# A change to a kernel

A Trainium2 kernel in raw Bass. Each change is traced through the code before it is run; then its result is given, and at the end why.

## The inputs

From the reference program:

~~~python
D_MODEL = 1024
BATCH = 1
SEQ = 256
DEPTH = 2
GRID_W = 64
CTX_LEN = 256
N_BRANCH = 3
BRANCH_W = 1024
Q_BLOCK = 128
EPS = 1e-6
ROPE_BASE = 10000.0
NEG_INF = -1e30
MLA_HEADS = 8
MLA_NOPE = 64
MLA_ROPE = 32
MLA_V = 128
MLA_Q_RANK = 384
MLA_KV_RANK = 256
DIFF_HEADS = 8
DIFF_HD = 64
DIFF_V = 2 * DIFF_HD
SWA_HEADS = 16
SWA_KV_HEADS = 4
SWA_GROUP = SWA_HEADS // SWA_KV_HEADS
SWA_HD = 64
WINDOW = 128
IN_SPLITS = (MLA_Q_RANK, MLA_KV_RANK, MLA_ROPE,
             DIFF_HEADS * 2 * DIFF_HD, DIFF_HEADS * 2 * DIFF_HD, DIFF_HEADS * DIFF_V,
             SWA_HEADS * SWA_HD, SWA_KV_HEADS * SWA_HD, SWA_KV_HEADS * SWA_HD,
             N_BRANCH * BRANCH_W, N_BRANCH * D_MODEL)
D_IN = sum(IN_SPLITS)
DEPTH_2 = 4
N_MIXERS = 3
CHUNK = 128
A_WIDTH = 2 * D_MODEL
A_GROUPS = 8
A_GROUP_DIM = A_WIDTH // A_GROUPS
HEAD_DIM = 128
B_HEADS = D_MODEL // HEAD_DIM
B_PATTERNS = ((128, 1), (512, 4), (2048, 16))
N_B_GROUPS = len(B_PATTERNS)
B_WIDTH = B_HEADS * HEAD_DIM
def setup_inputs(seed=0):
    out = dict(first_inputs(seed))
    for name, value in second_inputs(seed + 1).items():
        if name != "x":
            out[name + "_2"] = value
    return out
def setup_inputs(seed=0):
    import zlib
    import numpy as np
    out = dict(_drawn_inputs(seed))
    spreads = {}
    factors = {'b_mod': 3.304,
     'norm_g': 3.666,
     'mla_q_norm': 8.0,
     'mla_kv_norm': 8.0,
     'diff_subln': 6.383,
     'swa_sink': 8.0,
     'b_q_gain_2': 5.345,
     'b_k_gain_2': 6.35}
    for name, (base, spread) in spreads.items():
        noise = np.random.default_rng([zlib.crc32(name.encode()), seed]).standard_normal(out[name].shape)
        drawn = base * np.exp(spread * noise) if base else spread * noise
        out[name] = __import__('jax').numpy.asarray(drawn.astype(out[name].dtype))
    for name, factor in factors.items():
        out[name] = (out[name] * factor).astype(out[name].dtype)
    return out
~~~

## The kernel

This version passes the check below. Parts that the changes do not touch are left out, as marked.

~~~python
import math
from contextlib import ExitStack
import concourse.bass as bass
import numpy as np
from concourse import mybir
F32 = mybir.dt.float32
F32R = mybir.dt.float32r
ALU = mybir.AluOpType
ACT = mybir.ActivationFunctionType
AX_X = mybir.AxisListType.X
P = 128
D = 1024
KD = D // P
CTX_TILES = (0, 1)
# ... lines 15 to 29 left out
PART_SLOTS = 4
# ... lines 31 to 44 left out
SUMMED = ((0, 4), (0, 5), (1, 0), (1, 1), (1, 2), (1, 3), (1, 4), (1, 5))
# ... lines 46 to 54 left out
def summed_sides(l, j):
    return (1,) if l and j > 3 else (0, 1)
# ... lines 57 to 60 left out
    def sem(self, name):
        if name not in self.sems:
            self.sems[name] = self.ctx.enter_context(self.nc.semaphore(name))
        return self.sems[name]
    def up(self, name, key=None):
        self.count[name] = self.count.get(name, 0) + 1
        self.seen[name, key] = (name, self.count[name])
        return self.sem(name), 1
# ... lines 69 to 72 left out
    def at(self, name, key=None):
        if not self.known:
            return self.sem(name), 1
        other, value = self.known[name, key]
        if other == "emptied":
            return self.emptied(value)
        return self.sem(other), value
# ... lines 80 to 85 left out
    def filled(self, key):
        b, n = self.bank(key)
        return self.sem(f"bank{b}_filled"), n
    def emptied(self, key):
        b, n = self.bank(key)
        return self.sem(f"bank{b}_emptied"), n
    def empties(self, key):
        return self.sem(f"bank{self.bank(key)[0]}_emptied"), 1
class Unit:
    def __init__(self, kind, key, tiles, left, src, rows, col, width, **more):
        self.kind, self.key, self.tiles, self.left, self.width = kind, key, tiles, left, width
# ... lines 97 to 100 left out
        self.at = []
        self.riders = []
        self.pfirst = self.plast = None
def plan():
    steps, chunks, to_split = [], [], []
# ... lines 106 to 110 left out
    def place(u):
        u.pfirst = len(to_split)
        for n, chunk in enumerate(u.chunks):
            u.at.append(len(chunks))
            if u.kind != "mod":
                to_split.append(len(chunks))
            chunks.append(chunk)
            if u.key in CARRIERS and n % 2:
                sums, m = riding.pop(0)
                sums.at.append(len(chunks))
                u.riders.append((n, sums, m))
                chunks.append(sums.chunks[m])
        u.plast = len(to_split) - 1
# ... lines 124 to 129 stand in the diff
        steps[n] = ("gemm", steps[n][1], before)
    steps.append(("condition",))
    steps.append(("norm", 0, ALL_TILES))
    for l in (0, 1):
# ... lines 134 to 171 left out
        def finish(r):
            if r:
                gemm("z", ("z", l, r, 0), qt, ("h", l), w_in, D, OFF_Z + D * r, 512, j=0, l=l, r=r, tail=(l, r, qt))
# ... lines 175 to 182 stand in the diff
                     across=l == 0)
            if r == 2:
                steps.append(("gates", l, (0, 1) if l == 0 else (1,)))
# ... lines 186 to 192 left out
        for name, col, tiles in (("dq", OFF_DQ, qt), ("dk", OFF_DK, ALL_TILES)):
            for j in range(2):
                gemm("rope", (name, l, j), tiles, ("h", l), w_in, D, col + 512 * j, 512, j=j, name=name,
                     pool="wide" if j else "turn4")
# ... lines 197 to 225 left out
            gemm("update", ("o", l, j), qt, ("acc", l), ("w_out", l), D, 512 * j, 512, j=j, l=l, by_tile=renewing)
# ... lines 227 to 229 left out
        kind, j = i % 3, i // 3
# ... lines 231 to 278 left out
                gemm("add", ("x2", i, q), LAT_TILES, ("by",), ("b_w_out_2", j), D, 512 * q, 512, j=q, by_tile=q == 0)
# ... lines 280 to 306 left out
    return CTX_TILES if t in CTX_TILES else ALL_TILES
# ... lines 308 to 311 left out
def program(nc, dram, out, known):
    ctx = ExitStack()
    with ctx:
        S = Signals(nc, ctx, known)
        steps, chunks, to_split = plan()
        units = [s[1] for s in steps if s[0] == "gemm"]
        top = [(nc.sbuf_base + 63) // 64 * 64]
        def place(name, shape, dt=F32, at=None):
            size = 4 * int(np.prod(shape[1:]))
            where = top[0] if at is None else at
            if at is None:
                top[0] += (size + 31) // 32 * 32
            return nc.alloc_sbuf_tensor_at(name, shape, dt, offset=where)
# ... lines 325 to 343 left out
        KH = place("k_high", [P, 8, 512], F32R, at=R + K16)
# ... lines 345 to 352 left out
        KL_K = place("k_low_by_k", [P, 4, 512], F32R, at=R + K16 + K16 // 2)
# ... lines 354 to 365 left out
        XN = place("x_normed", [P, 4, D], at=R + 3 * K16)
# ... lines 367 to 376 left out
        JUNK = place("squares_junk", [P, 2, D], at=R)
        U = place("a_u", [P, 2, 2048], at=R)
        VV = place("a_v", [P, 2, 2048], at=R + K16)
        WIDEH = place("wide_high", [P, 16, 256], F32R, at=R + 2 * K16)
# ... lines 381 to 391 left out
        XC = place("c_x", [P, 2, 2048], at=R)
# ... lines 393 to 399 stand in the diff
        SMASK = place("tril", [P, 1, P])
        VCOL = place("vec_cols", [P, NVEC])
        VCOL2 = place("vec2_cols", [P, NVEC2])
        CCOL = place("cond_cols", [P, 2 * KD])
        COND = place("cond", [P, KD, 2])
        SIGC = place("cond_sigmoid", [P, KD, 2])
# ... lines 406 to 411 stand in the diff
# ... lines 412 to 421 left out
        STAT = place("stats", [P, 3, 32])
# ... lines 423 to 426 left out
        banks = [ctx.enter_context(nc.psum_tensor(f"bank{b}", [P, 512], F32)) for b in range(8)]
        POOL = {"wide": (0, 1, 2, 3), "turn": (4, 5), "out": (6, 7), "turn4": (4, 5, 6, 7), "out_turned": (6,), "back": (7,)}
        def mod_sums(l, j):
            if SUMMED.index((l, j)) % 2 == 0:
                return PTS[:, 0:1024].rearrange("p (s n) -> p s n", s=2)
            return SUMS_X if (l, j) in ((0, 5), (1, 3)) else SUMS_V
        def stage(n):
            return STG[:, 512 * (n % 4):512 * (n % 4) + 512]
# ... lines 435 to 441 left out
        def ps(key):
            return banks[S.bank(key)[0]]
# ... lines 444 to 561 left out
        def rotating(key):
            st = stage(turning_no[key])
            return st[:, 0:256], st[:, 256:512]
        def parted(u, b, lat):
# ... lines 566 to 573 stand in the diff
            if l:
                return [(rows, QH[:, h, cols], QL_LAT[:, h, :])]
            return [(rows, QH[:, h, cols], (QL_ACC if name == "dq" else QL_X)[:, h, cols])]
# ... lines 577 to 587 left out
        def _(sp):
            def rows(name, src, at, count, which):
# ... lines 590 to 607 left out
            sp.dma_start(IDENT[:, :], dram["k_ident"]).then_inc(S.sem("ident_landed"), 16)
# ... lines 609 to 617 left out
                    sp.dma_start(out[0, P * (t - 2):P * (t - 2) + P, cols], X[:, t, cols]).then_inc(S.sem("stored"), 16)
# ... lines 619 to 625 stand in the diff
                load(ROWS[at:at + count, which, :], src, "rows_landed")
            def mix_maps(l, qt):
# ... lines 628 to 633 left out
                for n, (t, h) in enumerate(todo):
                    nk = P * len(key_tiles(t))
                    p0, p1 = stage(n)[:, 0:nk], spare(n)[:, 0:nk]
                    if n + 1 < len(todo):
                        weight(n + 1, *todo[n + 1])
# ... lines 639 to 644 stand in the diff
                def spread(dst, src):
                    pool.dma_start(dst, src).then_inc(S.sem(f"rot_landed{l}"), 16)
                spread(KH[rows, 1:8, :], KH[rows, 0:1, :].to_broadcast([ROT, 7, 512]))
# ... lines 648 to 703 left out
            for t in ALL_TILES:
# ... lines 705 to 716 stand in the diff
            for t in ALL_TILES:
                x = dram["ctx"] if t in CTX_TILES else dram["x"]
# ... lines 719 to 726 stand in the diff
            load(BMASK[:, :, :], dram["k_b_mask"].rearrange("g p f -> p g f"), "b_mask_landed")
# ... lines 728 to 735 left out
            pool.wait_ge(*S.filled(("turn", "acc", 1, KD - 1)))
# ... lines 737 to 748 left out
            pool.wait_ge(S.sem("tables_landed"), 16 * 4)
        @block.tensor
        def _(pe):
# ... lines 752 to 757 left out
            def take(pool, key):
                b = POOL[pool][turns[pool] % len(POOL[pool])]
                turns[pool] += 1
                if uses[b]:
                    pe.wait_ge(*S.nth(f"bank{b}_emptied", uses[b]))
                uses[b] += 1
                S.use_bank(key, b, uses[b])
                return b
            def fills(b):
                return S.up(f"bank{b}_filled")
            def once(event):
                sem, value = event
                if (str(sem), value) not in waited:
                    waited.add((str(sem), value))
                    pe.wait_ge(sem, value)
# ... lines 773 to 833 left out
            def gemm(u, turned):
# ... lines 835 to 861 left out
                for n, (src, k0, kt, col, width) in enumerate(u.chunks):
# ... lines 863 to 881 left out
                    for t in u.tiles:
# ... lines 883 to 902 left out
                        if n == len(u.chunks) - 1:
                            mm.then_inc(*fills(b))
                            if t == u.tiles[-1]:
                                S.same("w_used", c, f"bank{b}_filled")
                        elif t == u.tiles[-1]:
# ... lines 908 to 913 stand in the diff
                last = u.width // P - 1
# ... lines 915 to 989 left out
            def turn(key, parts, pool="turn", after=()):
                for event in after:
                    once(S.at(*event))
                b = take(pool, key)
                for src, col in parts:
                    p, m = src.shape
                    mm = pe.transpose(banks[b][0:m, col:col + p], src, IDENT[0:p, 0:p])
                mm.then_inc(*fills(b))
# ... lines 998 to 1011 left out
            def modulation(l, j):
                if l or j > 3:
                    sum_up(l, j)
                elif j > 1:
                    select(l, j, "wide")
                    if j == 3:
                        for k in (6, 7):
# ... lines 1019 to 1031 stand in the diff
                b = take(pool, ("turn", "mod", l, j))
                for f in range(4):
                    mm = pe.matmul(banks[b][:, 2 * f:2 * f + 2], MODROW[0:98, P * (f % 2):P * (f % 2) + P],
                                   SEL[0:98, f // 2, :], start=True, stop=True)
                mm.then_inc(*fills(b))
# ... lines 1037 to 1041 left out
            def renewed(p):
                s, k, _, _ = side_piece(p)
# ... lines 1044 to 1065 left out
                          [(("turn", "c", l, k), [(MC[:, t, P * k:P * k + P], P * t) for t in tiles], "turn4",
                            [("c_normed", (l, part))]) for k in C_PIECES[part]])
                if part == "kv":
                    rot = slice(QR + KVR - NOPE, QR + KVR + ROT)
                    turn_late(3, [(("turn", "rot", l), [(MC[:, t, rot], P * t) for t in tiles], "turn4",
                                   [("k_rot", l)])])
            def turn_qk(u):
                width, pieces = qk_parts(u)
                for t in u.tiles:
                    once(S.at("staged", (u.key, t)))
                    st = stage(stage_no[u.key, t])
                    turn(("turn", u.key, t), [(st[:, width * n:width * n + width], P * n) for n in range(pieces)],
                         "turn4")
            def qk_ready(l, r, t, h):
                if r == 0:
                    once(S.at("q_parted", (l, items(l, 0, LAT_TILES if l else ALL_TILES).index((t, h - h % 2)))))
                    once(S.at("k_parted", (l, h // 2)))
                    once((S.sem(f"rot_landed{l}"), 16 * (6 if l else 2)))
                    return
                q, k = {1: ((("dq", l, h // 4), h % 4), (("dk", l, h // 4), h % 4)),
# ... lines 1086 to 1091 stand in the diff
                        once(S.emptied((("ukv", l, h // 2), "ctx" if kt in CTX_TILES else "lat")))
                        continue
                    once(S.emptied(({1: ("dv", l, h // 4), 2: ("sv", l)}[r], kt)))
# ... lines 1095 to 1200 left out
                                             for k in range(4 * half, 4 * half + 4)])
# ... lines 1202 to 1217 stand in the diff
# ... lines 1218 to 1221 left out
            def a_mix(i, j):
# ... lines 1223 to 1226 left out
                for t in LAT_TILES:
                    for g in range(0, 8, 2):
# ... lines 1229 to 1232 left out
                        mm.then_inc(*fills(b))
# ... lines 1234 to 1309 left out
            def c_pool(q):
# ... lines 1311 to 1313 left out
                for h in range(2):
# ... lines 1315 to 1321 left out
                    mm.then_inc(*fills(b))
            def store():
                pass
# ... lines 1325 to 1335 stand in the diff
                todo[step[0]](*step[1:])
        @block.scalar
        def _(act):
# ... lines 1339 to 1348 left out
            def link(ins):
                ins.then_inc(*S.up("scalar_step"))
                act.wait_ge(*S.nth("scalar_step", S.count["scalar_step"]))
            def prepare(upto):
                while prepared[0] < min(upto, len(to_split)):
                    n = prepared[0]
                    c = to_split[n]
                    _, _, kt, _, width = chunks[c]
                    raw, landed = landing(c)
                    act.wait_ge(*landed)
                    act.wait_ge(*S.at("w_used", to_split[n - PART_SLOTS] if n >= PART_SLOTS else last_in_part[n]))
                    nc.scalar.activation(WH[:, n % PART_SLOTS, 0:kt, 0:width], raw[:, 0:kt, 0:width],
                                         ACT.Copy).then_inc(*S.up("w_high", c))
                    prepared[0] += 1
# ... lines 1363 to 1368 left out
            def gemm(u, turned):
# ... lines 1370 to 1380 left out
                if u.key == ("o", 0, 1):
                    renew(u)
# ... lines 1383 to 1389 stand in the diff
                    if turned:
# ... lines 1391 to 1398 left out
            def rotate(u):
                blocks = u.width // P
                scale = q_scale(u) or 1.0
                for b in range(blocks + 1):
                    if b < blocks:
                        key = (u.key, b)
                        n = turning_no[key]
                        swapped, _ = rotating(key)
                        act.wait_ge(*S.filled(key))
                        if u.tiles[0] in CTX_TILES:
                            for rows, hi, _ in parted(u, b, False):
                                nc.scalar.activation(hi, ps(key)[rows, 0:256], ACT.Copy, scale=scale)
                        if n >= 4:
# ... lines 1412 to 1426 stand in the diff
                    act.wait_ge(*S.filled(("turn",) + mods[-1]))
                mods.append(key)
                nc.scalar.copy(MODROW[0:98, :], ps((key, 0))[0:98, 0:256]).then_inc(*S.empties((key, 0)))
# ... lines 1430 to 1679 left out
                    high(("turn", "rot", l), KH[NOPE:MQ, 0, :], ps(("turn", "rot", l))[NOPE:MQ, :])
            def turn_qk(u):
                for n in range(len(u.tiles)):
                    turn_piece(u, n)
            def turn_piece(u, n):
                width, pieces = qk_parts(u)
                for t in u.tiles[n:n + 1]:
# ... lines 1687 to 1691 left out
                    cols = slice(P * t, P * t + P)
                    j = u.more["j"]
# ... lines 1694 to 1699 stand in the diff
                ring = 4 if r == 1 else 6
# ... lines 1701 to 1794 left out
            def gates(l, kinds):
                for s in kinds:
                    for j in range(2):
                        key = ("gate", l, s, j)
                        act.wait_ge(*S.filled(key))
                        nc.scalar.copy(gate(l, s, j), halves(ps(key)[:, :])).then_inc(*S.empties(key))
            def final_norm():
                act.wait_ge(*S.at("variance", "final"))
# ... lines 1803 to 1810 stand in the diff
                    act.wait_ge(*S.filled(key))
                    nc.scalar.copy(WST[:, 4 * h:4 * h + 4, :],
# ... lines 1813 to 1818 left out
            def turn_wide(i, q):
                for h in range(2):
                    k = 4 * q + 2 * h
                    key = ("turn", "wide", i, k // 2)
                    if i == 2:
                        act.wait_ge(*S.filled(key))
                        for n in range(2):
                            col = VEC2["c_scale"] + k + n
                            last = nc.scalar.activation(WIDEH[:, k + n, :], ps(key)[:, 256 * n:256 * n + 256],
                                                        ACT.Identity, scale=VCOL2[:, col:col + 1])
                        last.then_inc(*S.up("turned_high", key))
# ... lines 1830 to 1866 left out
            def store():
                pass
            by_key = {u.key: u for u in units}
# ... lines 1870 to 1880 stand in the diff
                todo[step[0]](*step[1:])
        @block.vector
        def _(dve):
# ... lines 1884 to 1886 left out
            by_key = {u.key: u for u in units}
            modulated = set()
            carried = {sums.at[m] - 1: (sums.at[m], sums, m) for u in units for _, sums, m in u.riders}
            def link(ins):
                ins.then_inc(*S.up("vector_step"))
                dve.wait_ge(*S.nth("vector_step", S.count["vector_step"]))
            def prepare(upto):
                while prepared[0] < min(upto, len(to_split)):
                    c = to_split[prepared[0]]
                    _, _, kt, _, width = chunks[c]
                    dve.wait_ge(*S.at("w_high", c))
                    s = prepared[0] % PART_SLOTS
                    raw, _ = landing(c)
                    if prepared[0] < PART_SLOTS:
                        dve.wait_ge(*S.at("w_used", last_in_part[PART_SLOTS + prepared[0]]))
                    v.tensor_tensor(WL[:, s, 0:kt, 0:width], raw[:, 0:kt, 0:width],
                                    WH[:, s, 0:kt, 0:width].bitcast(F32), ALU.subtract).then_inc(*S.up("w_low", c))
                    prepared[0] += 1
                    if c in carried:
                        add_modulation(*carried[c])
            def add_modulation(c, sums, m):
# ... lines 1908 to 1910 left out
                if m == 0:
                    dve.wait_ge(*S.at("cond"))
                    for r in (0, 1):
# ... lines 1914 to 1920 stand in the diff
                    for s in sides:
                        part, scale = mod_sums(l, j)[:, s, :], COND[:, k, s:s + 1]
                        if k == 0:
                            ins = v.tensor_scalar(part, raw[:, kk, :], scale, None, ALU.mult)
                        else:
                            dve.wait_ge(*S.at("mod_step", (l, j, s, k - 1)))
                            ins = v.scalar_tensor_tensor(out=part, in0=raw[:, kk, :], scalar=scale, in1=part,
# ... lines 1928 to 1932 left out
            def low(key, dst, src, hi, scale=None):
                dve.wait_ge(*S.at("turned_high", key))
                if scale is None:
                    ins = v.tensor_tensor(dst, src, hi.bitcast(F32), ALU.subtract)
                else:
                    ins = v.scalar_tensor_tensor(out=dst, in0=src, scalar=scale, in1=hi.bitcast(F32),
                                                 op0=ALU.mult, op1=ALU.subtract)
                ins.then_inc(*S.empties(key))
            def gemm(u, turned):
# ... lines 1942 to 1947 left out
                if u.key == ("o", 0, 1):
                    renew(u)
# ... lines 1950 to 1956 stand in the diff
# ... lines 1957 to 1961 left out
# ... lines 1962 to 1994 stand in the diff
                    kind = u.kind
                    j = u.more.get("j")
                    cols = slice(512 * j, 512 * j + 512) if j is not None else None
                    if kind == "mla_kv":
                        if t == "keys":
                            l = u.more["l"]
                            dve.wait_ge(*S.at("turned_high", key))
                            for m in range(2):
                                h = 2 * j + m
                                lo = mla_k_low(l, h, slice(0, NOPE), 512)
                                hi, k_all = KH[0:NOPE, h, :], src[NOPE * m:NOPE * m + NOPE, :]
                                if l and h > 3:
                                    hi, k_all = halves(hi), halves(k_all)
                                ins = v.tensor_tensor(lo, k_all, hi.bitcast(F32), ALU.subtract)
# ... lines 2009 to 2134 left out
                v.tensor_tensor(gain, gain, VCOL[:, VEC["final_norm"]:VEC["final_norm"] + KD],
                                ALU.mult).then_inc(*S.up("final_gain"))
            def condition():
# ... lines 2138 to 2141 left out
                for half in range(2):
                    ins = v.tensor_tensor(SEL[:, half, :], IDENT[:, 32 * half:32 * half + 2],
# ... lines 2144 to 2148 left out
            def lambda_sums():
                dve.wait_ge(S.sem("small_landed"), 16 * 10)
                dve.wait_ge(S.sem("tables_landed"), 16 * 4)
                link(v.tensor_tensor(LAMP[:, :, :, :], LAMV[:, :, 0::2, :], LAMV[:, :, 1::2, :], ALU.mult))
                v.tensor_reduce(LAMS[:, :, :], LAMP[:, :, :, :], AX_X, ALU.add).then_inc(*S.up("lam_sums"))
# ... lines 2154 to 2163 left out
            def modulation(l, j):
# ... lines 2165 to 2178 stand in the diff
                        a = VEC["norm_g"] + 4 * half
                        g = VCOL[:, a:a + 4].unsqueeze(2).to_broadcast([P, 4, 2])
                        v.scalar_tensor_tensor(out=HA[:, 0, 4 * half:4 * half + 4, :],
                                               in0=MODV[:, 0, KD + 4 * half:KD + 4 * half + 4, :], scalar=1.0, in1=g,
                                               op0=ALU.add, op1=ALU.mult).then_inc(*S.up("h_affine", (0, half)))
                if l and all((l, q) in modulated for q in range(4)) and ("h", l) not in modulated:
                    modulated.add(("h", l))
                    g = VCOL[:, VEC["norm_g"] + KD * l:VEC["norm_g"] + KD * l + KD].unsqueeze(2).to_broadcast([P, KD, 2])
                    v.scalar_tensor_tensor(out=HA[:, l, :, :], in0=MODV[:, l, KD:2 * KD, :], scalar=1.0, in1=g,
                                           op0=ALU.add, op1=ALU.mult).then_inc(*S.up("h_affine", l))
            def deviation(l, tiles):
# ... lines 2190 to 2193 left out
                v.tensor_scalar(STAT[:, 1, a:b], STAT[:, 0, a:b], 1.0 / D, EPS, ALU.mult,
                                ALU.add).then_inc(*S.up("variance", l))
# ... lines 2196 to 2456 left out
            def turn_y(l, r, qt):
                a = P * qt[0]
                for k in range(KD):
# ... lines 2460 to 2463 left out
                    low(key, YL[:, k, a:512], ps(key)[:, a:512], YH[:, k, a:512],
                        scale=VCOL[:, col:col + 1] if r == 1 else None)
            def turn_acc(l, qt, half):
# ... lines 2467 to 2469 left out
                for k in range(4 * half, 4 * half + 4):
                    key = ("turn", "acc", l, k)
                    if l == 0:
                        dve.wait_ge(*S.at("turned_high", key))
                        v.tensor_tensor(AL[:, k, :], ACC_T[:, k, :], AH_G[:, k, :].bitcast(F32),
                                        ALU.subtract).then_inc(*S.up("acc_split", k))
                        continue
# ... lines 2477 to 2490 stand in the diff
                dve.wait_ge(S.sem("b_mask_landed"), 16 * 8)
                for q in range(KD // 2):
# ... lines 2493 to 2501 left out
            def mask_spatial(i):
# ... lines 2503 to 2605 left out
            def store():
                pass
# ... lines 2608 to 2618 stand in the diff
                todo[step[0]](*step[1:])
# ... lines 2620 to 2667 left out
    _, known = built(None)
    nc, _ = built(known)
    r = _run(nc, [arrays], core_ids=[0])
    return r.results[0]["out_0_dram"]
~~~

## The check

Each version is built for the chip and then run in the instruction-level simulator with its race detector on. The run must end, and the outputs must be finite and agree with the reference within bounds. A version can fail by a data race, a semaphore race, a deadlock, NaN or inf, wrong values, a read of memory that it has not written, or a refusal by the build. The simulator fills memory that was never written with NaN and refuses most reads of bytes that still belong to an earlier tile.

## Change 1, to the kernel above

~~~diff
--- before.py
+++ after.py
@@ -124,6 +124,8 @@
         steps.append(("gemm", u, None))
         if u.riders and u.riders[-1][2] == len(u.riders[-1][1].chunks) - 1:
             steps.append(("modulation",) + u.riders[-1][1].key[1:])
+        if u.kind == "rope":
+            steps.append(("rotate", u))
         return u
     def with_turn(before):
         n = max(n for n, step in enumerate(steps) if step[0] == "gemm")
@@ -175,8 +177,6 @@
             gemm("z", ("z", l, r, 1), qt, ("h", l), w_in, D, OFF_Z + D * r + 512, 512, j=1, l=l, r=r,
                  tail=None if r else (l, r, qt))
             for j in range(2):
-                if r == 2 and j == 1:
-                    steps.append(("gate_diagonals", l, (0, 1) if l == 0 else (1,)))
                 if j == 1:
                     steps.append(("turn_y", l, r, qt))
                 gemm("gm", ("gm", l, r, j), qt, ("h", l), w_in, D, OFF_GM + D * r + 512 * j, 512, j=j,
@@ -393,7 +393,6 @@
         YC = place("c_y", [P, 2, 2048], at=R + K16)
         MT = place("c_pool_matrix", [P, 4, 384], at=R + 4 * K16)
         IDENT = place("ident", [P, P])
-        ONES = place("ones", [P, P])
         CSH = place("rope_hd", [P, 2, 256])
         CSM = place("rope_mla", [P, 2, 2, 32])
         CSB = place("rope_b", [P, 2, 2, 32])
@@ -406,6 +405,7 @@
         UNUSED = place("table_results", [P, 32])
         MODV = place("mod_cols", [P, 2, 24, 2])
         HA = place("h_scale", [P, 2, KD, 2])
+        MODR = place("mod_reduced", [P, 4, 2])
         LAMV = place("lam_rows", [P, 2, 4, 64], at=R)
         LAMP = place("lam_products", [P, 2, 2, 64], at=R + 2048)
         LAMS = place("lam_sums", [P, 2, 2])
@@ -566,8 +566,8 @@
             l, name, j = u.key[1], u.more["name"], u.more["j"]
             cols = slice(256, 512) if lat else slice(0, 256)
             if name == "sk":
-                return [(slice(64 * m, 64 * m + 64), KH[64 * d:64 * d + 64, 2 * b + m, cols],
-                         KL_K[64 * d:64 * d + 64, 2 * b + m, cols]) for m in range(2) for d in range(2)]
+                return [(slice(64 * m, 64 * m + 64), KH[64 * m:64 * m + 64, 2 * b + m, cols],
+                         KL_K[64 * m:64 * m + 64, 2 * b + m, cols]) for m in range(2)]
             h, rows = 4 * j + b, slice(0, P)
             if name == "dk":
                 return [(rows, KH[:, h, cols], k_low(l, 1, h, 1, cols).rearrange("p a c -> p (a c)"))]
@@ -619,7 +619,7 @@
             sp.wait_ge(S.sem("stored"), 64)
         @block.gpsimd
         def _(pool):
-            nc.gpsimd.memset(ONES[:, :], 1.0).then_inc(*S.up("ones"))
+            by_key = {u.key: u for u in units}
             def load(dst, src, name):
                 pool.dma_start(dst, src).then_inc(S.sem(name), 16)
             def rows(name, src, at, count, which):
@@ -639,6 +639,38 @@
                     pool.wait_ge(*S.at("map_scaled", (l, t, h)))
                     nc.gpsimd.tensor_tensor(p0, p0, p1, ALU.add).then_inc(*S.up("maps_mixed", (l, t, h)))
                     S.same("probs", (l, 1, t, h), "maps_mixed")
+            def rotate(key):
+                u = by_key[key]
+                blocks = u.width // P
+                for b in range(blocks + 1):
+                    if b < blocks:
+                        key = (u.key, b)
+                        swapped, rotated = rotating(key)
+                        pool.wait_ge(*S.at("halves_swapped", key))
+                        nc.gpsimd.tensor_tensor(swapped, swapped, CSH[:, 1, :], ALU.mult).then_inc(*S.up("sines", key))
+                        pool.wait_ge(*S.at("sines", key))
+                        pool.wait_ge(*S.emptied(key))
+                        nc.gpsimd.tensor_tensor(rotated, rotated, swapped, ALU.add).then_inc(*S.up("rotated", key))
+                    if b:
+                        key = (u.key, b - 1)
+                        _, rotated = rotating(key)
+                        pool.wait_ge(*S.at("lat_high", key))
+                        parts = parted(u, b - 1, True)
+                        if len(parts) > 1:
+                            pool.wait_ge(*S.at("rotated", (u.key, min(b, blocks - 1))))
+                        for rows, hi, lo in parts:
+                            ins = nc.gpsimd.tensor_tensor(lo, rotated[rows, :], hi.bitcast(F32), ALU.subtract)
+                        ins.then_inc(*S.up("rope_parted", key))
+                        if len(parts) > 1:
+                            pool.wait_ge(*S.at("rope_parted", key))
+            def spread_keys(l):
+                for b in range(2):
+                    pool.wait_ge(*S.at("rope_parted", (("sk", l), b)))
+                    for m in range(2):
+                        own, other = slice(64 * m, 64 * m + 64), slice(64 - 64 * m, 128 - 64 * m)
+                        for part in (KH, KL_K):
+                            pool.dma_start(part[other, 2 * b + m, :],
+                                           part[own, 2 * b + m, :]).then_inc(S.sem(f"keys_spread{l}"), 16)
             def spread_rotated(l):
                 rows = slice(NOPE, MQ)
                 pool.wait_ge(*S.at("rot_split", l))
@@ -705,12 +737,21 @@
                 for j in range(2):
                     pool.wait_ge(*S.emptied((("t", 0, 0, j), t)))
             load(acc_spill, ACC_T[:, :, :].rearrange("p k n -> p (k n)"), "acc_saved")
+            pool.wait_ge(S.sem("tables_landed"), 16 * 4)
+            pool.wait_ge(S.sem("acc_saved"), 16)
+            for name in ("dq", "dk"):
+                for j in range(2):
+                    rotate((name, 0, j))
             mix_maps(0, ALL_TILES)
             for m in range(2):
                 pool.wait_ge(*S.filled(("s", 0, 1, ALL_TILES[-1], DH - 1, m)))
             pool.wait_ge(S.sem("acc_saved"), 16)
             load(ACC_T[:, :, :].rearrange("p k n -> p (k n)"), acc_spill, "acc_back")
             load_window(0, ALL_TILES)
+            rotate(("sk", 0))
+            spread_keys(0)
+            for j in range(2):
+                rotate(("sq", 0, j))
             sliding(0, ALL_TILES)
             for h in (SH - 2, SH - 1):
                 pool.wait_ge(*S.filled(("s", 0, 2, ALL_TILES[-1], h, 0)))
@@ -719,8 +760,15 @@
                 load(X[:, t, :], x[0, P * (t % 2):P * (t % 2) + P, :], f"x{t}_back")
             spread_rotated(1)
             part_queries(1, LAT_TILES)
+            for name in ("dq", "dk"):
+                for j in range(2):
+                    rotate((name, 1, j))
             mix_maps(1, LAT_TILES)
             load_window(1, LAT_TILES)
+            rotate(("sk", 1))
+            spread_keys(1)
+            for j in range(2):
+                rotate(("sq", 1, j))
             sliding(1, LAT_TILES)
             for h in (SH - 2, SH - 1):
                 pool.wait_ge(*S.filled(("s", 1, 2, LAT_TILES[-1], h, 0)))
@@ -908,6 +956,8 @@
                             mm.then_inc(*S.up("w_used", c))
                 if turned and not turns_inside(u):
                     turn_qk(turned)
+            def rotate(u):
+                pass
             def gemm_turned(u):
                 open_banks = {}
                 a = P * u.tiles[0]
@@ -1019,13 +1069,9 @@
                             turn(*h_piece(0, k, "out"))
             def sum_up(l, j):
                 pe.wait_ge(*S.at("mod_summed", (l, j)))
-                once(S.at("ones"))
-                b = take("turn", ("turn", "mod", l, j))
-                for f in range(4):
-                    for s in summed_sides(l, j):
-                        mm = pe.matmul(banks[b][:, 2 * f + s:2 * f + s + 1], mod_sums(l, j)[:, s, P * f:P * f + P],
-                                       ONES[:, 0:1], start=True, stop=True)
-                mm.then_inc(*fills(b))
+                for s in summed_sides(l, j):
+                    turn(("turn", "mod", l, j, s), [(mod_sums(l, j)[:, s, P * f:P * f + P], P * f) for f in range(4)],
+                         {(1, 0): "out", (1, 1): "out", (1, 4): "out", (1, 5): "wide"}.get((l, j), "turn"))
             def select(l, j, pool):
                 once(S.emptied((("mod", l, j), 0)))
                 once(S.at("selection"))
@@ -1086,6 +1132,8 @@
                         2: ((("sq", l, h // 8), h % 8 // 2), (("sk", l), h // 8))}[r]
                 once(S.at("rope_parted", q))
                 once(S.at("rope_parted", k))
+                if r == 2:
+                    once((S.sem(f"keys_spread{l}"), 16 * 8))
             def values_ready(l, r, t, h):
                 for kt in key_tiles(t):
                     if r == 0:
@@ -1202,16 +1250,12 @@
             def gates(l, kinds):
                 for s in kinds:
                     for j in range(2):
-                        pe.wait_ge(*S.at("diag", (l, s, j)))
-                        once(S.at("ones"))
-                        b = take("out", ("gate", l, s, j))
-                        n = 2 * s + j
-                        pe.matmul(banks[b][:, :], ONES[:, :], stage(n), start=True, stop=True).then_inc(*fills(b))
+                        f = 2 * KD + 4 * j
+                        turn(("gate", l, s, j), [(MODV[:, l, f + q, s:s + 1].to_broadcast([P, P]), P * q)
+                                                 for q in range(4)], "out", [("mod_cols", (l, 4 + j))])
             def final_norm():
                 pass
             def mask_spatial(i):
-                pass
-            def gate_diagonals(l, kinds):
                 pass
             def spatial(i):
                 pe.wait_ge(*S.at("ws_masked", i))
@@ -1325,11 +1369,11 @@
             todo = dict(gemm=gemm, vectors=vectors, condition=condition, modulation=modulation, norm=norm, small=small,
                         lambda_sums=lambda_sums,
                         renew_ctx=renew_ctx, renew_lat=renew_lat, split_h=split_h, turn_h2=turn_h2, mla_norm=mla_norm, turn_c=turn_c,
-                        turn_qk=turn_qk,
+                        turn_qk=turn_qk, rotate=rotate,
                         attend_first=attend_first, attend=attend, head_norm=head_norm, turn_y=turn_y,
                         head_squares=head_squares,
                         turn_acc=turn_acc, b_first=b_first,
-                        gate_diagonals=gate_diagonals, gates=gates, final_norm=final_norm, mask_spatial=mask_spatial,
+                        gates=gates, final_norm=final_norm, mask_spatial=mask_spatial,
                         spatial=spatial, a_norm=a_norm, a_mix=a_mix, turn_wide=turn_wide, b_attend=b_attend,
                         turn_b=turn_b, c_pool=c_pool, store=store)
             for step in steps:
@@ -1383,7 +1427,6 @@
                     return
                 prepare(u.plast + PART_SLOTS)
                 if u.kind == "rope":
-                    rotate(u)
                     return
                 for n, t in enumerate(u.tiles):
                     take_out(u, t)
@@ -1412,15 +1455,18 @@
                             act.wait_ge(*S.at("rope_parted", turning[n - 4]))
                         for q in range(4):
                             a, other = 32 * q, 32 * (q ^ 1)
-                            last = nc.scalar.copy(swapped[a:a + 32, :], ps(key)[other:other + 32, 256:512])
+                            last = nc.scalar.activation(swapped[a:a + 32, :], ps(key)[other:other + 32, 256:512],
+                                                        ACT.Copy, scale=scale)
                         last.then_inc(*S.up("halves_swapped", key))
                     if b:
                         key = (u.key, b - 1)
                         _, rotated = rotating(key)
                         act.wait_ge(*S.at("rotated", key))
                         for rows, hi, _ in parted(u, b - 1, True):
-                            last = nc.scalar.activation(hi, rotated[rows, :], ACT.Copy, scale=scale)
+                            last = nc.scalar.copy(hi, rotated[rows, :])
                         last.then_inc(*S.up("lat_high", key))
+                    if b == 2:
+                        prepare(u.plast + PART_SLOTS + 1)
             def take_modulation(key):
                 act.wait_ge(*S.filled((key, 0)))
                 if mods:
@@ -1694,6 +1740,8 @@
                     nc.scalar.mul(QT[0:MQ, 4 * j:4 * j + 4, cols], src, SCALE[0]).then_inc(*S.empties(key))
             def attend_first(l, r, qt):
                 load_table(ACT.Exp)
+                if r:
+                    act.wait_ge(*S.at("rope_parted", (("dk", l, 1) if r == 1 else ("sq", l, 1), 3)))
                 attend(l, r, qt, 0, FIRST)
             def attend(l, r, qt, start=FIRST, stop=None):
                 todo = items(l, r, qt)
@@ -1803,8 +1851,6 @@
                 nc.scalar.activation(STAT[:, 1, 2:4], STAT[:, 1, 2:4], ACT.Sqrt).then_inc(*S.up("deviation", "final"))
             def mask_spatial(i):
                 pass
-            def gate_diagonals(l, kinds):
-                pass
             def spatial(i):
                 for h in range(2):
                     key = ("turn", "ws", i, h)
@@ -1870,11 +1916,11 @@
             todo = dict(gemm=gemm, vectors=vectors, condition=condition, modulation=modulation, norm=norm, small=small,
                         lambda_sums=lambda_sums,
                         renew_ctx=renew_ctx, renew_lat=renew_lat, split_h=split_h, turn_h2=turn_h2, mla_norm=mla_norm, turn_c=turn_c,
-                        turn_qk=turn_qk,
+                        turn_qk=turn_qk, rotate=rotate,
                         attend_first=attend_first, attend=attend, head_norm=head_norm, turn_y=turn_y,
                         head_squares=head_squares,
                         turn_acc=turn_acc, b_first=b_first,
-                        gate_diagonals=gate_diagonals, gates=gates, final_norm=final_norm, mask_spatial=mask_spatial,
+                        gates=gates, final_norm=final_norm, mask_spatial=mask_spatial,
                         spatial=spatial, a_norm=a_norm, a_mix=a_mix, turn_wide=turn_wide, b_attend=b_attend,
                         turn_b=turn_b, c_pool=c_pool, store=store)
             for step in steps:
@@ -1914,7 +1960,8 @@
                         if (l, j) in SUMMED[4 * r:4 * r + 2]:
                             dve.wait_ge(*S.at("pt_used", (0, r, len(items(0, r, ALL_TILES)) - 1)))
                     if SUMMED.index((l, j)) > 1:
-                        dve.wait_ge(*S.filled(("turn", "mod") + SUMMED[SUMMED.index((l, j)) - 2]))
+                        before = SUMMED[SUMMED.index((l, j)) - 2]
+                        dve.wait_ge(*S.filled(("turn", "mod") + before + (1,)))
                 sides = summed_sides(l, j)
                 for kk in range(KT):
                     k = KT * m + kk
@@ -1950,7 +1997,6 @@
                     return
                 prepare(u.plast + PART_SLOTS)
                 if u.kind == "rope":
-                    rotate(u)
                     return
                 for n, t in enumerate(u.tiles):
                     take_out(u, t)
@@ -1962,33 +2008,27 @@
                 if u.key in before_norm:
                     prepare(u.plast + PART_SLOTS + 1)
             def rotate(u):
-                blocks = u.width // P
                 scale = q_scale(u)
-                def part(key, src, lat):
-                    for rows, hi, lo in parted(u, key[1], lat):
-                        if scale is None:
-                            ins = v.tensor_tensor(lo, src[rows, :], hi.bitcast(F32), ALU.subtract)
-                        else:
-                            ins = v.scalar_tensor_tensor(out=lo, in0=src[rows, :], scalar=scale, in1=hi.bitcast(F32),
-                                                         op0=ALU.mult, op1=ALU.subtract)
-                    return ins
                 if u.key[0] == "dq" and u.key[1] == 0:
                     dve.wait_ge(S.sem("acc_saved"), 16)
-                for b in range(blocks + 1):
-                    if b < blocks:
-                        key = (u.key, b)
-                        swapped, rotated = rotating(key)
-                        dve.wait_ge(*S.at("halves_swapped", key))
-                        if u.tiles[0] in CTX_TILES:
-                            part(key, ps(key)[:, 0:256], False)
-                        v.tensor_tensor(rotated, ps(key)[:, 256:512], CSH[:, 0, :], ALU.mult).then_inc(*S.empties(key))
-                        link(v.tensor_tensor(swapped, swapped, CSH[:, 1, :], ALU.mult))
-                        v.tensor_tensor(rotated, rotated, swapped, ALU.add).then_inc(*S.up("rotated", key))
-                    if b:
-                        key = (u.key, b - 1)
-                        _, rotated = rotating(key)
-                        dve.wait_ge(*S.at("lat_high", key))
-                        part(key, rotated, True).then_inc(*S.up("rope_parted", key))
+                for b in range(u.width // P):
+                    key = (u.key, b)
+                    _, rotated = rotating(key)
+                    dve.wait_ge(*S.at("halves_swapped", key))
+                    for rows, hi, lo in parted(u, b, False) if u.tiles[0] in CTX_TILES else ():
+                        if scale is None:
+                            v.tensor_tensor(lo, ps(key)[rows, 0:256], hi.bitcast(F32), ALU.subtract)
+                        else:
+                            v.scalar_tensor_tensor(out=lo, in0=ps(key)[rows, 0:256], scalar=scale, in1=hi.bitcast(F32),
+                                                   op0=ALU.mult, op1=ALU.subtract)
+                    if scale is None:
+                        ins = v.tensor_tensor(rotated, ps(key)[:, 256:512], CSH[:, 0, :], ALU.mult)
+                    else:
+                        ins = v.scalar_tensor_tensor(out=rotated, in0=ps(key)[:, 256:512], scalar=scale, in1=CSH[:, 0, :],
+                                                     op0=ALU.mult, op1=ALU.mult)
+                    ins.then_inc(*S.empties(key))
+                    if b == 2:
+                        prepare(u.plast + PART_SLOTS + 1)
             def take_out(u, t):
                 for key in ((u.key, t),):
                     src = ps(key)
@@ -2165,14 +2205,24 @@
                 key = ("turn", "mod", l, j)
                 if (l, j) == (0, 3):
                     prepare(1)
-                dve.wait_ge(*S.filled(key))
                 f = VEC["b_mod"] + 24 * l + 4 * j
                 sides = slice(summed_sides(l, j)[0], 2)
                 bias = VCOL[:, f:f + 4].unsqueeze(2).to_broadcast([P, 4, 2])
                 cols = MODV[:, l, 4 * j:4 * j + 4, :]
-                v.tensor_tensor(cols[:, :, sides], ps(key)[:, 0:8].rearrange("p (f s) -> p f s", s=2)[:, :, sides],
-                                bias[:, :, sides], ALU.add).then_inc(*S.empties(key))
-                dve.wait_ge(*S.emptied(key))
+                if (l, j) in SUMMED:
+                    for s in summed_sides(l, j):
+                        dve.wait_ge(*S.filled(key + (s,)))
+                        v.tensor_reduce(MODR[:, :, s], ps(key + (s,))[:, :].rearrange("p (f k) -> p f k", f=4), AX_X,
+                                        ALU.add).then_inc(*S.empties(key + (s,)))
+                        dve.wait_ge(*S.emptied(key + (s,)))
+                    v.tensor_tensor(cols[:, :, sides], MODR[:, :, sides], bias[:, :, sides],
+                                    ALU.add).then_inc(*S.up("mod_cols", (l, j)))
+                    dve.wait_ge(*S.at("mod_cols", (l, j)))
+                else:
+                    dve.wait_ge(*S.filled(key))
+                    v.tensor_tensor(cols[:, :, sides], ps(key)[:, 0:8].rearrange("p (f s) -> p f s", s=2)[:, :, sides],
+                                    bias[:, :, sides], ALU.add).then_inc(*S.empties(key))
+                    dve.wait_ge(*S.emptied(key))
                 modulated.add((l, j))
                 for half in range(2) if l == 0 else ():
                     if j == half + 2:
@@ -2477,14 +2527,6 @@
                     low(key, AL[:, k, a:512], ps(key)[:, a:512], AH[:, k, a:512])
             def gates(l, kinds):
                 pass
-            def gate_diagonals(l, kinds):
-                for s in kinds:
-                    for j in range(2):
-                        st = stage(2 * s + j)
-                        for q in range(4):
-                            f = 2 * KD + 4 * j + q
-                            ins = v.tensor_scalar(st[:, P * q:P * q + P], IDENT[:, :], MODV[:, l, f, s:s + 1], None, ALU.mult)
-                        ins.then_inc(*S.up("diag", (l, s, j)))
             def final_norm():
                 deviation("final", LAT_TILES)
                 link(v.tensor_copy(RSTD[:, :], STAT[:, 2, 2:4]))
@@ -2608,11 +2650,11 @@
             todo = dict(gemm=gemm, vectors=vectors, condition=condition, modulation=modulation, norm=norm, small=small,
                         lambda_sums=lambda_sums,
                         renew_ctx=renew_ctx, renew_lat=renew_lat, split_h=split_h, turn_h2=turn_h2, mla_norm=mla_norm, turn_c=turn_c,
-                        turn_qk=turn_qk,
+                        turn_qk=turn_qk, rotate=rotate,
                         attend_first=attend_first, attend=attend, head_norm=head_norm, turn_y=turn_y,
                         head_squares=head_squares,
                         turn_acc=turn_acc, b_first=b_first,
-                        gate_diagonals=gate_diagonals, gates=gates, final_norm=final_norm, mask_spatial=mask_spatial,
+                        gates=gates, final_norm=final_norm, mask_spatial=mask_spatial,
                         spatial=spatial, a_norm=a_norm, a_mix=a_mix, turn_wide=turn_wide, b_attend=b_attend,
                         turn_b=turn_b, c_pool=c_pool, store=store)
             for step in steps:
~~~

### Trace

1. The hunks in order.
- `plan`: each rope unit gets a `("rotate", u)` step after its gemm and after any modulation step. The `gate_diagonals` step goes.
- Placement: `ONES` (512 bytes a partition) goes and `MODR` (32 bytes) comes.
- `parted`, "sk": two pieces instead of four, each staying on its own 64 partitions.
- Pool: `rotate`, `spread_keys`, new waits, and calls placed in the queue.
- PE: `sum_up` becomes transposes under keys `("turn","mod",l,j,s)`; `qk_ready` waits for `keys_spread`; `gates` becomes transposes of a broadcast column.
- ACT: `rotate` scales while swapping; an extra `prepare`; `attend_first` waits for `rope_parted`.
- DVE: `rotate` loses the sine product, the sum and the latent low part; `modulation` reduces into `MODR`; the `before` wait takes a side.

2. `sum_up`. For (0,4) both sides run. Each `turn` puts four [128,128] fp32 transposes at columns 0, 128, 256 and 384 of one bank, 512 columns in all. The Trainium skill puts a PSUM bank at 512 fp32 values, so it is exactly full. Transposes do not accumulate with each other here, so sharing the bank is harmless. The DVE view `"p (f k) -> p f k", f=4` is [128,4,128], and its X sum is [128,4], matching `MODR[:, :, s]`. Summing over k of the transposed data is the sum over the original partitions, which the ONES product gave. The values agree.

3. `MODR` ordering. Each reduce is followed by `dve.wait_ge(*S.emptied(key + (s,)))`; the add follows, and `S.at("mod_cols", (l, j))` is awaited before the next unit can rewrite `MODR`. For l=1, j=4, `sides` is slice(1,2), so only column 1 is read, and only column 1 was written. No unwritten value is read.

4. Is `mod_sums` overwritten too early? The reuse wait is now `S.filled(("turn", "mod") + before + (1,))`. Side 1 exists for every SUMMED pair and is transposed last. PE matmuls complete in program order, so side 0 has been read as well. The ACT wait on `S.filled(("turn",) + mods[-1])` concerns modulation outputs that went through MODROW, which are the `select` pairs, and keeps the old key. Consumers in left-out lines that might name the old summed key cannot be checked.

5. `gates`. `f = 2*KD + 4*j` is 16 or 20, the columns written by modulation 4+j. `MODV[:, l, f+q, s:s+1]` broadcast to [128,128] and transposed gives row m, column p equal to MODV[p], so all rows carry the gate. That equals ONES times the diagonal. The operands are fp32 in SBUF and the output is a PSUM bank. The event `mod_cols (l,4+j)` is produced before the consumer, since the removed diagonals read the same columns at an earlier step. For l=1 kinds is (1,), the side that exists. ACT still waits for `filled` and empties the bank.

6. `rotate`, the first block of dq, n=0. ACT waits for `filled`, writes the context high part, swaps with the scale and raises `halves_swapped`. DVE then does the context low part and `rotated = ps*scale*CSH0`, and raises `emptied`. Pool multiplies `swapped` by `CSH[:, 1, :]`, waits on its own `sines`, waits for `emptied`, adds, and raises `rotated`. ACT copies the high part and raises `lat_high`; Pool subtracts. Scaling each term before the sum equals scaling the sum. Pool touches no PSUM: both operands are SBUF.

7. Can the cycle lock? ACT at b=1 swaps block 1 before waiting for `rotated(0)`. Pool at b=1 needs `halves_swapped(1)` and `emptied(1)`, then `lat_high(0)`. ACT raises the first without needing Pool's block 1. At n=4 ACT waits for `rope_parted` of `turning[0]`; Pool issued that at its b=1 and needs nothing from n=4. At the end, b=4, only block 3 is handled. No cycle. DVE's write of slot n%4 follows `halves_swapped(n)`, hence `rope_parted(n-4)`.

8. Pool's own hazards. The Trainium skill says consecutive Pool instructions are not a barrier between its cores. Sines to sum is waited, sum to subtraction passes through `lat_high`, and around the sk pieces, which keep rows 64m in source, high and low alike, Pool waits for `rotated` before and for `rope_parted` after. These are ordered.

9. sk copies. For b in 0,1, m in 0,1 and two parts there are 8 DMAs of 16 each, and PE waits for `16 * 8`. Own and other rows are 0:64 and 64:128, swapped for m=1, so every half is filled. The DMA reads all 512 columns. ACT's context high writes precede `lat_high` on the same in-order engine; DVE's context low writes precede `emptied`, which Pool awaited. The low part precedes `rope_parted`, which `spread_keys` awaits. The skill's requirement of the full count before use is met.

10. Is KH still read by branch 1 when the copies land? Pool waits at l=0 on `S.filled(("s", 0, 1, ALL_TILES[-1], DH - 1, m))`. At l=1 the chain passes through `lat_high`; ACT rewrites the same KH rows itself, as it did before, so copies come later than an already ordered write.

11. Pool queue order. dq and dk come after the `acc_saved` wait, which DVE's dq rotation also takes, so QL_ACC is free. `tables_landed` covers CSH. mix_maps needs attention, which needs dk, so that order fits. sk after mix_maps fits because sk overwrites the keys of branch 1. sk before sq fits `("sq", l, 1)` being the last block awaited by `attend_first`. The plan lines for sk and sq are left out.

12. The new rotate step follows a modulation step if a rope unit's last rider is the last chunk of its sum. A j=0 dq or dk unit holds banks 4 to 7 ("turn4") until its rotation, so a modulation needing those banks first would lock. A j=1 dq or dk unit sits in "wide" and would not. CARRIERS is left out, so this cannot be decided; the table of pools in `sum_up` is the only visible guide.

13. The extra `prepare` goes to `plast + PART_SLOTS + 1`, waiting at most for `w_used` of `u`'s last chunk, which PE finishes without ACT's rotation. sk has two blocks, so DVE never reaches b == 2 there; its later `prepare` catches up, and no increment is missed.

14. Stage reuse after rotation. The last low part is now on Pool, and ACT writing maps into stages could overrun it. `act.wait_ge(*S.at("rope_parted", ...3))` in `attend_first` closes that for r=1 and r=2.

15. Weighing. No visible line breaks order or value. The riskiest new access is the copy of KH and KL_K halves read by PE in branch 2; `once((S.sem(f"keys_spread{l}"), 16 * 8))` closes it. What remains is a possible lock from step 12 in unseen lists. The forecast is a pass, with deadlock as the chief alternative.

Verdict before the run: it passes the check (chance of passing: 73 in 100).

### Result

The version passed the check.

## Why change 1 passed

A near version failed with a data race:

~~~text
RaceCondition: Single-core race (core 0)
WRITE(stage_56) without proper synchronization with prior op READ(stage_56) which is Pool instruction #302, but this WRITE is only synchronized with Pool instructions through #301.
Prior Instruction I-1993 :  PL TensorTensor wait:S[lat_high]>=41 out=[dt.float32r@k_low_by_acc_69_set+1280:[[2048, 128], [1, 256]]] in=[dt.float32@stage_56_set+256:[[3072, 128], [1, 256]], dt.float32@k_high_61_set+3328:[[4096, 128], [1, 256]]] op=AluOpType.subtract  update:S[rope_parted]++1
[cut]
~~~

From that version to this one:

~~~diff
--- before.py
+++ after.py
@@ -1741,4 +1741,6 @@
             def attend_first(l, r, qt):
                 load_table(ACT.Exp)
+                if r:
+                    act.wait_ge(*S.at("rope_parted", (("dk", l, 1) if r == 1 else ("sq", l, 1), 3)))
                 attend(l, r, qt, 0, FIRST)
             def attend(l, r, qt, start=FIRST, stop=None):
~~~

The place most easily broken is the staging slots at the handover from rotation to attention. Pool's `rotate` reads `rotated`, half of a `stage` slot, for the low part as its last act per block; `mix_maps` shows the same `stage(n)` carrying attention maps. The closing line is `act.wait_ge(*S.at("rope_parted", ...))` in `attend_first`.

The near version lacks it. Its message names a Pool subtract reading `stage_56`, waiting for `lat_high` 41. Layer 0 has 26 blocks (dq 8, dk 8, sk 2, sq 8); layer 1 adds dq 8 and dk 4, so 41 is block 2 of `("dk", 1, 1)`. Offset 3328 = 6*512 + 256 agrees: head 6, latent columns.

Before that subtract, Pool issues the sum for block 3. ACT waits on that sum's `rotated`, likely #301, before the last `lat_high`, but on neither following low part. The unsynchronized WRITE, whose engine is cut, is likely ACT's map write. The added wait names block 3, later than block 2 in the `rope_parted` count, so it covers both subtracts.

The deciding rule is from the code and message: `rotated` orders the sum, not the later read.

On a chip. No chip run of this version is shown, and a pass in the simulator leaves that open.

The trace in hindsight. The forecast was right. Step 14 decided it, and the near version's run confirms its suspicion. Step 15 ranked the `keys_spread` copies as the riskiest access instead.

Step 10 is false at "ACT rewrites the same KH rows itself, as it did before": the new `parted` has ACT write only rows 64m to 64m+63 of each sk slot. The other 64 rows come only from the Pool DMA, where formerly `for d in range(2)` gave both halves. The ordering still held in the run.

Steps 11, 12 and partly 4 rest on left-out lines. The result settles step 12's doubt for this kernel: no lock occurred.

To carry over. When the last read of a shared staging buffer moves to another engine, check that the buffer's next writer waits on that read's own completion, for the last blocks too, and not only on an earlier event of the same engine.
